# A change to a kernel

A Trainium2 kernel in Tile. Each change is traced through the code before it is run; then its result is given, and at the end why.

## The inputs

From the reference program:

~~~python
D_MODEL = 1024
BATCH = 1
SEQ = 512
DEPTH = 2
N_EVEN = (DEPTH + 1) // 2
N_ODD = DEPTH // 2
NORM_EPS = 1e-6
ROPE_THETA = 10000.0
NEG_INF = -1e30
DN_HEADS = 4
DN_HEAD_DIM = 128
DN_WIDTH = DN_HEADS * DN_HEAD_DIM
DN_CONV = 3
DN_CHUNK = 64
DN_COLS = 4 * DN_WIDTH + 4 * DN_HEADS
DIL_HEADS = 8
DIL_HEAD_DIM = 64
DIL_WIDTH = DIL_HEADS * DIL_HEAD_DIM
DIL_PATTERNS = ((128, 1), (512, 4), (2048, 16))
AB_IN = DN_COLS + 3 * DIL_WIDTH
AB_OUT = DN_WIDTH + DIL_WIDTH
RET_HEADS = 4
RET_KEY_DIM = 64
RET_VAL_DIM = 128
RET_QK = RET_HEADS * RET_KEY_DIM
RET_V = RET_HEADS * RET_VAL_DIM
RET_CHUNK = 64
RET_COLS = 2 * RET_QK + 2 * RET_V
HY_WIDTH = 512
HY_SHORT = 3
HY_EMB = 33
HY_ORDER = 64
HY_TARGET = 1e-2
HY_FAST = 0.3
HY_SLOW = 1.5
CD_IN = RET_COLS + 3 * HY_WIDTH
CD_OUT = RET_V + HY_WIDTH
D_FF = 2816
FFN_CONV = 3
kernel_name = 'bidir_hybrid_deltanet_dilated_retention_hyena'
f32 = jnp.float32
~~~

The reference program's inputs, by name, type and shape:

~~~text
x: float32 [1, 512, 1024]
norm_mix: float32 [2, 1024]
norm_ffn: float32 [2, 1024]
final_norm: float32 [1024]
ab_w_in: float32 [1, 1024, 3600]
dn_conv_w: float32 [1, 3, 1536]
dn_a_log: float32 [1, 2, 4]
dn_dt_bias: float32 [1, 2, 4]
dn_norm_w: float32 [1, 128]
ab_w_out: float32 [1, 1024, 1024]
cd_w_in: float32 [1, 1024, 3072]
ret_log_decay: float32 [1, 2, 4]
hy_conv_w: float32 [1, 3, 1536]
hy_conv_b: float32 [1, 1536]
hy_w1: float32 [1, 33, 64]
hy_b1: float32 [1, 64]
hy_f1: float32 [1, 64]
hy_w2: float32 [1, 64, 64]
hy_b2: float32 [1, 64]
hy_f2: float32 [1, 64]
hy_w3: float32 [1, 64, 1024]
hy_bias: float32 [1, 512]
cd_w_out: float32 [1, 1024, 1024]
ffn_w_in: float32 [2, 1024, 5632]
ffn_conv_w: float32 [2, 3, 2816]
ffn_conv_b: float32 [2, 2816]
ffn_w_out: float32 [2, 2816, 1024]
~~~

## The kernel

This version passes the check below. Parts that the changes do not touch are left out, as marked.

~~~python
import math
from contextlib import ExitStack
import numpy as np
import concourse.bass as bass
import concourse.tile as tile
from concourse import mybir
F32 = mybir.dt.float32
F32R = mybir.dt.float32r
AF = mybir.ActivationFunctionType
ALU = mybir.AluOpType
AX = mybir.AxisListType
PSUM = bass.MemoryType.PSUM
S = 512
D = 1024
DFF = 2816
NT = 4
# ... lines 17 to 19 left out
def host_constants():
# ... lines 21 to 39 left out
    cs = np.cos(th).astype(f32)
# ... lines 41 to 44 left out
    wf = np.full((128, 4), 2.0 / 1024, f32)
    wf[0, 0] = 1.0 / 1024
# ... lines 47 to 53 left out
    st = np.arange(511, dtype=f32) / f32(511)
    d0, d1 = f32(math.log(1e-2) / 1.5), f32(math.log(1e-2) / 0.3)
    dl = np.abs(np.concatenate([d0 * (f32(1) - st) + d1 * st, [d1]]).astype(f32))
    c["decay"] = np.exp((-tl[:, None] * dl[None, :]).astype(f32).astype(np.float64)).astype(f32)
    return c
def bc(ap, shape):
    return ap.to_broadcast(shape)
# ... lines 61 to 71 stand in the diff
            self.ss[t] = k.sm.tile([128, 4], F32, tag="ss", name="ss", bufs=8)
        jk = k.sm.tile([128, 512], F32, tag="jk", name="jk", bufs=1)
        k.nc.scalar.activation(jk, k.x[:, t, half * 512:half * 512 + 512], AF.Square, scale=1.0 / 32,
                               accum_out=self.ss[t][:, half:half + 1])
    def scale(self, t):
        k, ss = self.k, self.ss[t]
        nc = k.nc
        self.square(t, 1)
        nc.gpsimd.tensor_scalar(ss[:, 2:3], ss[:, 0:1], ss[:, 1:2], EPS, op0=ALU.add, op1=ALU.add)
        nc.gpsimd.tensor_tensor(ss[:, 3:4], ss[:, 2:3], k.mhalf[:, 0:1], op=ALU.pow)
        xn = k.xp.tile([128, D], F32, tag="xn", name="xn")
# ... lines 83 to 88 stand in the diff
        if self.h is None:
            self.h = [[k.big.tile([128, 4, S], F32R, tag="h", name=f"h{n}{g}") for g in range(2)] for n in "hl"]
        xn = self.xn[t]
        for g in range(2):
            pt = k.wk((128, 4, 128), "nt")
            for j in range(4):
                kk = 4 * g + j
                k.nc.tensor.transpose(pt[:, j, :], xn[:, kk * 128:kk * 128 + 128], k.ident)
            sl = slice(t * 128, t * 128 + 128)
            k.split(self.h[0][g][:, :, sl], self.h[1][g][:, :, sl], pt)
    def ht(self, k, sl=slice(0, S)):
        return [v[k // 4][:, k % 4, sl] for v in self.h]
class K:
    def __init__(self, ctx, tc, I):
        self.tc, self.nc, self.I = tc, tc.nc, I
        nc = self.nc
        pool = lambda n, b, **kw: ctx.enter_context(tc.tile_pool(name=n, bufs=b, **kw))
        self.cst = pool("cst", 1)
        self.big = pool("big", 4)
        self.wp = pool("wp", 2)
        self.yp = pool("yp", 4)
# ... lines 110 to 124 stand in the diff
        return self.ps.tile(list(shape), F32, tag="wk", name=nm)
    def split(self, hi, lo, src):
        self.nc.scalar.copy(hi, src)
        self.nc.vector.tensor_sub(lo, src, hi)
    def want_cols(self, w, c0, n=128):
        self.queue.append((w[:, c0:c0 + n].rearrange("(k p) c -> p k c", p=128), [128, KT, n]))
    def want_rows(self, w, r0, nk, c0=0):
        self.queue.append((w[r0:r0 + nk * 128, c0:c0 + 512].rearrange("(k p) c -> p k c", p=128), [128, nk, 512]))
    def fetch(self):
        src, shape = self.queue.pop(0)
        raw = self.wp.tile(shape, F32, tag="raw", name="raw", bufs=3)
# ... lines 136 to 142 stand in the diff
            self.fetch()
        return self.ready.pop(0)
    def mm3(self, out, a, b, start, stop):
        mm = self.nc.tensor.matmul
        mm(out, a[0], b[0], start=start, stop=False)
        mm(out, a[0], b[1], start=False, stop=False)
        mm(out, a[1], b[0], start=False, stop=stop)
    def proj_t(self, w, n, out, sl=slice(0, S)):
        for k in range(KT):
            self.mm3(out, (w[0][:, k, :], w[1][:, k, :]), n.ht(k, sl), k == 0, k == KT - 1)
    def first(self, n, left, cols):
        ws, accs = [], []
# ... lines 155 to 157 left out
        for half in range(2):
# ... lines 159 to 164 left out
    def proj_tok(self, n, out_fn, filler=None):
        accs = [self.acc(nm=f"pt{t}") for t in range(NT)]
        for c in range(4):
            w = self.get()
            for t in range(NT):
                for j in range(2):
                    kk = 2 * c + j
# ... lines 172 to 205 stand in the diff
                self.want_rows(w, r0 + j * 128, 2, half * 512)
    def conv3(self, out, ps, w, o, b=None):
        nc = self.nc
        w0, w1, w2 = [w[:, k:k + 1] for k in o]
        if b is None:
# ... lines 211 to 228 left out
    def rstd(self, ss, scale, eps, out):
        nc = self.nc
        t = self.sm.tile(list(ss.shape), F32, tag="rst", name="rst")
        nc.gpsimd.tensor_scalar(t, ss, scale, eps, op0=ALU.mult, op1=ALU.add)
        nc.gpsimd.tensor_tensor(out, t, self.mhalf[:, :ss.shape[1]], op=ALU.pow)
    def y_tiles(self):
        return [[self.yp.tile([128, 2, S], F32R, tag="y", name=f"y{n}{a}") for a in range(2)] for n in "hl"]
# ... lines 236 to 241 stand in the diff
            for f in range(g0, g1):
                self.want_cols(win, f * 128)
                self.want_cols(win, DFF + f * 128)
            self.want_out(wout, g0 * 128, g1 - g0)
    def ffn(self, l, norm, left, nxt):
        nc = self.nc
        NF = DFF // 128
        with ExitStack() as ctx:
            fp = ctx.enter_context(self.tc.tile_pool(name=f"ffn{l}", bufs=1))
            cw = self.ffn_cw[l]
            for g0, g1 in ((0, 12), (12, 22)):
                gh, gl = [], []
                for f in range(g0, g1):
# ... lines 255 to 262 left out
                    sl = fp.tile([128, S], F32, tag="sl", name="sl", bufs=2)
                    nc.scalar.activation(sl, c, AF.Silu)
                    nc.vector.tensor_mul(sl, up, sl)
                    hi = fp.tile([128, S], F32R, tag="ghi", name="ghi", bufs=12)
                    lo = fp.tile([128, S], F32R, tag="glo", name="glo", bufs=12)
# ... lines 268 to 274 stand in the diff
        self.ffn_cw = [self.rows_t(self.cst, [I["ffn_conv_w"][l].rearrange("k (f p) -> (k f) p", p=128),
                                              I["ffn_conv_b"][l].rearrange("(f p) -> f p", p=128)], f"ffncw{l}") for l in range(2)]
    def load_rope(self, pool):
        rope = pool.tile([128, 2, S], F32, name="rope")
        self.nc.sync.dma_start(rope, self.I["rope"])
        return rope
    def rope_split(self, pool, rope, ps, tag, bufs, scale=1.0):
# ... lines 282 to 290 left out
        hi = pool.tile([128, S], F32R, tag=tag + "h", name=tag + "h", bufs=bufs)
        lo = pool.tile([128, S], F32R, tag=tag + "l", name=tag + "l", bufs=bufs)
        self.split(hi, lo, t)
        return hi, lo
    def want_dilated(self):
# ... lines 296 to 301 left out
                for k in range(4):
                    self.want_rows(w, k * 256, 2, B0 + 1024)
# ... lines 304 to 310 stand in the diff
            dp = ctx.enter_context(self.tc.tile_pool(name="dil", bufs=1))
            rope = self.load_rope(dp)
# ... lines 313 to 323 left out
                st = self.sm.tile([128, 6], F32, tag="st", name="st", bufs=8)
# ... lines 325 to 336 left out
            def turn(p, i):
                for e in range(2):
                    tp = self.wk((128, 4, 128), "tp")
                    for j in range(4):
                        nc.tensor.transpose(tp[:, j, :], sm[p, i, e][:, j * 128:j * 128 + 128], self.ident)
                    t = dp.tile([128, 4, 128], F32, tag="pT", name="pT", bufs=4)
                    (V.tensor_copy if e else nc.scalar.copy)(t, tp)
                    pT[p, i, e] = t
# ... lines 345 to 361 left out
            for u in range(len(units) + 3):
                if u < len(units):
                    scores(*units[u])
                if 0 <= u - 2 < len(units):
                    turn(*units[u - 2])
                if 0 <= u - 3:
# ... lines 368 to 374 stand in the diff
        for which in (1, 0, 2):
            for h in range(4):
# ... lines 377 to 392 stand in the diff
            nc.tensor.transpose(bt[:, c, :], bs[:, c * 128:(c + 1) * 128], self.ident[:16, :16])
        T = lambda nm, sh=(128, 4, 8): dp.tile(list(sh), F32, name=nm)
# ... lines 395 to 402 left out
        V.tensor_scalar(e, e, 1.0, None, op0=ALU.add)
# ... lines 404 to 406 left out
        V.tensor_tensor(u, u, y, op=ALU.min)
        nc.scalar.activation(e, u, AF.Exp)
        nc.scalar.activation(row[:, 1, :], row[:, 1, :], AF.Exp)
        V.tensor_scalar(u, e, 1.0, None, op0=ALU.add)
        nc.scalar.activation(g, u, AF.Ln)
        V.tensor_scalar(u, u, -1.0, None, op0=ALU.add)
        V.tensor_scalar(g2, u, 0.0, None, op0=ALU.is_equal)
        V.tensor_tensor(u, u, g2, op=ALU.add)
        V.reciprocal(u, u)
        V.tensor_tensor(g2, g2, e, op=ALU.mult)
        V.tensor_tensor(e, e, u, op=ALU.mult)
        V.tensor_tensor(g, g, e, op=ALU.mult)
        V.tensor_tensor(g, g, g2, op=ALU.add)
        V.tensor_scalar(y, y, 0.0, None, op0=ALU.max)
        V.tensor_tensor(g, g, y, op=ALU.add)
# ... lines 422 to 431 left out
        self.eG = [eg[:, 32 * d:32 * d + 16].rearrange("p (c h) -> p c h", c=4) for d in range(2)]
        self.eR = [eg[:, 32 * d + 16:32 * d + 32].rearrange("p (c h) -> p c h", c=4) for d in range(2)]
        self.eT = eg[:, 64:96].rearrange("p (c d) -> p c d", c=4)
        self.neG = T("neG", (128, 2, 4, 4))
# ... lines 436 to 451 stand in the diff
            if which == 2:
                nc.scalar.copy(V_[:, :, h, :], tp)
                return
            ss = self.sm.tile([128, 4], F32, tag="dss", name="dss", bufs=2)
            for cc in range(4):
                jk = self.sm.tile([128, 128], F32, tag="jk2", name="jk2", bufs=1)
                nc.scalar.activation(jk, tp[:, cc, :], AF.Square, accum_out=ss[:, cc:cc + 1])
            r = self.sm.tile([128, 4, 1], F32, tag="dr", name="dr", bufs=2)
            self.rstd(ss, 1.0, 1e-6, r[:, :, 0])
# ... lines 461 to 539 stand in the diff
                        s_ = P[d][r, 4 * c:4 * c + 4, r]
                        if d == 0:
# ... lines 542 to 628 stand in the diff
                if st:
                    for d, c in enumerate(cs):
# ... lines 631 to 646 stand in the diff
                for d, c in enumerate(cs):
# ... lines 648 to 655 stand in the diff
                        for h in range(4):
# ... lines 657 to 663 stand in the diff
                            nc.tensor.matmul(sp[d][:, h, :], kd[:, h, :], vn[d][:, h, :], start=True, stop=True)
                        for h in range(4):
                            if st:
# ... lines 667 to 698 stand in the diff
            for s in range(2):
                self.want_cols(w, which * 256 + s * 128)
# ... lines 701 to 703 left out
    def retention(self, n, left):
        nc, I = self.nc, self.I
        V = nc.vector
        with ExitStack() as ctx:
            rp = ctx.enter_context(self.tc.tile_pool(name="ret", bufs=1))
# ... lines 709 to 732 left out
            def scores(h):
                q, k = qk[0, h // 2], qk[1, h // 2]
                r = slice(64 * (h % 2), 64 * (h % 2) + 64)
                for j in range(4):
                    sp = self.wk(nm="rsp")
                    self.mm3(sp, [a[r, j * 128:(j + 1) * 128] for a in k], [a[r, :] for a in q], True, True)
                    t = rp.tile([128, S], F32, tag=f"sd{j}", name=f"sd{j}", bufs=2)
                    o = 384 - 128 * j
# ... lines 741 to 747 stand in the diff
                    scores(h + 1)
                for i in range(4):
                    for j in range(4):
                        nc.tensor.matmul(O[i][:, h, :], sd[h, j][:, i * 128:(i + 1) * 128], v[:, j, h * 128:(h + 1) * 128], start=(j == 0), stop=(j == 3))
            Os = []
            for t in range(4):
# ... lines 754 to 763 stand in the diff
    def sin_layer(self, hp, o, ps, b, f):
        nc = self.nc
        V = nc.vector
        a = self.g2(hp, "sa")[:64]
        n = self.g2(hp, "sn")[:64]
        V.tensor_scalar(a, ps, b, f, op0=ALU.add, op1=ALU.mult)
# ... lines 770 to 773 left out
        c2 = math.floor((2 * math.pi - c1) * 2 ** 20) / 2 ** 20
# ... lines 775 to 780 left out
        nc, I = self.nc, self.I
        h2 = hp.tile([64, S], F32, name="h2")
        ws = hp.tile([64, 2, 512], F32, name="ws")
# ... lines 784 to 792 left out
        for i, nm in enumerate(("hy_b1", "hy_f1", "hy_b2", "hy_f2")):
# ... lines 794 to 796 left out
        ps = self.wk((64, S), "hm")
# ... lines 798 to 801 left out
        ps = self.wk((64, S), "hm")
# ... lines 803 to 810 left out
    def hyena(self, n):
        nc, I = self.nc, self.I
        V = nc.vector
        with ExitStack() as ctx:
            hp = ctx.enter_context(self.tc.tile_pool(name="hy", bufs=1))
# ... lines 816 to 819 left out
            wf = hp.tile([128, 4], F32, name="wf")
# ... lines 821 to 826 left out
            def turn(ct):
                tp = self.wk((128, 4, 128), "tp")
                for t in range(4):
                    nc.tensor.transpose(tp[:, t, :], u[:, ct, t * 128:(t + 1) * 128], self.ident)
                for a in range(2):
                    self.split(uh[a][:, :, ct * 128:(ct + 1) * 128], ul[a][:, :, ct * 128:(ct + 1) * 128], tp[:, 2 * a:2 * a + 2, :])
# ... lines 833 to 837 left out
                    v.append(tile_("tab", F32R))
                self.split(tab[i][0][k], tab[i][1][k], raw)
            for ct in range(4):
                for which in (2, 1, 0):
# ... lines 842 to 849 left out
                    elif which == 0:
                        turn(pend)
                        pend = None
                if ct == 0:
                    next(mlp)
                elif ct == 1:
                    hid, ws3 = next(mlp)
                else:
# ... lines 858 to 867 stand in the diff
                    ps = self.wk(nm="fp")
# ... lines 869 to 872 left out
                    self.split(hs[0][:, t, :], hs[1][:, t, :], dc)
                return [[x[:, t, :] for t in range(4)] for x in hs]
            H = []
            Hn = hp.tile([128, 512], F32, name="Hn")
# ... lines 877 to 890 stand in the diff
                    V.memset(Hi[0:1, 0, :], 0.0)
# ... lines 892 to 899 stand in the diff
                V.tensor_mul(b, vp, H[1][:, ft, :])
                nc.gpsimd.tensor_sub(a, a, b)
                c, d = self.xp.tile([128, S], F32, tag="xn", name="zc"), self.xp.tile([128, S], F32, tag="xn", name="zd")
                V.tensor_mul(c, vp, hb)
# ... lines 904 to 915 left out
            for ct in range(4):
                ps = self.acc(nm="yp")
                c = slice(ct * 128, ct * 128 + 128)
                for i, Zx in enumerate(Z):
                    for ft in range(4):
                        self.mm3(ps, [z[:, ft, c] for z in Zx], [tb[ft] for tb in tab[i]], i + ft == 0, i + ft == 4)
                t = self.xp.tile([128, S], F32, tag="xn", name="yt")
# ... lines 923 to 929 stand in the diff
    I, nc = k.I, k.nc
# ... lines 931 to 936 left out
    k.want_out(I["cd_w_out"][0], 0, 4)
# ... lines 938 to 962 stand in the diff
_INS = ['x', 'norm_mix', 'norm_ffn', 'final_norm', 'ab_w_in', 'dn_conv_w', 'dn_a_log', 'dn_dt_bias',
# ... lines 964 to 970 left out
    arrays, I = {}, {}
# ... lines 972 to 975 left out
        I[n] = nc.dram_tensor(f"in_{n}_dram", a.shape, mybir.dt.from_np(a.dtype), kind="ExternalInput").ap()
# ... lines 977 to 982 left out
~~~

## The check

Each version is built for the chip and then run in the instruction-level simulator with its race detector on. The run must end, and the outputs must be finite and agree with the reference within bounds. A version can fail by a data race, a semaphore race, a deadlock, NaN or inf, wrong values, a read of memory that it has not written, or a refusal by the build. The simulator fills memory that was never written with NaN and refuses most reads of bytes that still belong to an earlier tile. Tile gives a tile its slot at its first write; tiles of one tag take their slots in the order in which the code first writes them, while other ready work may be reordered; a deadlock over slots is found when the kernel is built.

## Change 1, to the kernel above

~~~diff
--- before.py
+++ after.py
@@ -61,11 +61,11 @@
 class Norm:
     out = None
     def __init__(self, k, src):
-        self.k = k
-        nc = k.nc
-        self.w = k.cst.tile([128, D], F32, tag="nrow", name="nrow")
-        nc.sync.dma_start(self.w, bc(src, [128, D]))
+        self.k, self.src = k, src
         self.ss, self.xn, self.h = {}, {}, None
+    def load(self):
+        self.w = self.k.cst.tile([128, D], F32, tag="nrow", name="nrow")
+        self.k.nc.sync.dma_start(self.w, bc(self.src, [128, D]))
     def square(self, t, half):
         k = self.k
         if half == 0:
@@ -83,6 +83,8 @@
         for h in range(2):
             sl = slice(h * 512, h * 512 + 512)
             nc.vector.scalar_tensor_tensor(xn[:, sl], k.x[:, t, sl], ss[:, 3:4], self.w[:, sl], op0=ALU.mult, op1=ALU.mult)
+            if self.out is not None:
+                nc.sync.dma_start(self.out[t * 128:t * 128 + 128, sl], xn[:, sl])
         self.xn[t] = xn
     def turn(self, t):
         k = self.k
@@ -110,15 +112,15 @@
         self.xp = pool("xp", 2)
         self.sm = pool("sm", 4)
         self.ps = pool("ps", 4, space=PSUM)
-        self.x = self.cst.tile([128, NT, D], F32, name="x")
         self.ident = self.cst.tile([128, 128], F32, name="ident")
         self.mhalf = self.cst.tile([128, 4], F32, name="mhalf")
         nc.sync.dma_start(self.ident, I["ident"])
         nc.vector.memset(self.mhalf, -0.5)
-        self.queue, self.ready = [], []
-    def load_x(self, x):
-        for t in range(NT):
-            self.nc.sync.dma_start(self.x[:, t, :], x[0, t * 128:(t + 1) * 128, :])
+        self.queue, self.ready, self.pool_lo = [], [], False
+    def new_x(self, nm="x"):
+        return self.cst.tile([128, NT, D], F32, tag="x", name=nm)
+    def load_x(self, t):
+        self.nc.sync.dma_start(self.x[:, t, :], self.I["x"][0, t * 128:(t + 1) * 128, :])
     def acc(self, shape=(128, 512), nm="acc"):
         return self.ps.tile(list(shape), F32, tag="acc", name=nm)
     def wk(self, shape=(128, 512), nm="wk"):
@@ -136,7 +138,8 @@
         self.nc.sync.dma_start(raw, src)
         hi = self.wp.tile(shape, F32R, tag="whi", name="whi", bufs=WB)
         lo = self.wp.tile(shape, F32R, tag="wlo", name="wlo", bufs=WB)
-        self.split(hi, lo, raw)
+        self.nc.scalar.copy(hi, raw)
+        (self.nc.gpsimd if self.pool_lo else self.nc.vector).tensor_tensor(lo, raw, hi, op=ALU.subtract)
         self.ready.append((hi, lo))
     def get(self):
         while self.queue and len(self.ready) < 2:
@@ -172,34 +175,47 @@
                     self.mm3(accs[t], n.ht(kk, slice(t * 128, t * 128 + 128)), (w[0][:, j, :], w[1][:, j, :]), kk == 0, kk == KT - 1)
         for t in range(NT):
             out_fn(t, accs[t])
+    def out_unit(self, ws, y, t, half, nxt=None, acc=None, k0=0, start=True):
+        if acc is None:
+            acc = self.acc(nm="oacc")
+        n = 2 * len(ws)
+        for j in range(n):
+            self.mm3(acc, y(k0 + j, t), [v[:, j % 2, :] for v in ws[j // 2]], start and j == 0, j == n - 1)
+        xs = self.x[:, t, half * 512:half * 512 + 512]
+        self.nc.vector.tensor_add(xs, acc, xs)
+        if nxt:
+            if half:
+                nxt.scale(t)
+            else:
+                nxt.square(t, 0)
+    def out_proj4(self, y, nxt=None, order=(0, 1, 2, 3), before={}):
+        if nxt:
+            nxt.load()
+        ws = [self.get() for _ in range(4)]
+        for i, t in enumerate(order):
+            before.get(i, lambda: None)()
+            for half in range(2):
+                self.out_unit(ws[2 * half:2 * half + 2], y, t, half, nxt)
+            if nxt and i and nxt.out is None:
+                nxt.turn(order[i - 1])
+        return [order[-1]]
     def out_proj(self, y, nk, nxt=None):
-        nc = self.nc
+        if nxt:
+            nxt.load()
         for half in range(2):
             accs = [self.acc(nm=f"oacc{t}") for t in range(NT)]
-            done = 0
-            while done < nk:
-                n = min(4, nk - done)
-                ws = [self.get() for _ in range(n // 2)]
-                last = done + n == nk
+            n = nk - 8 if half else nk - 2
+            for k0 in range(0, n, 2):
+                w = self.get()
                 for t in range(NT):
-                    for j in range(n):
-                        kk = done + j
-                        a = [v[kk][:, t * 128:t * 128 + 128] for v in y]
-                        self.mm3(accs[t], a, [v[:, j % 2, :] for v in ws[j // 2]], kk == 0, kk == nk - 1)
-                    if last:
-                        xs = self.x[:, t, half * 512:half * 512 + 512]
-                        nc.vector.tensor_add(xs, accs[t], xs)
-                        if nxt and half:
-                            nxt.scale(t)
-                            if nxt.out is not None:
-                                nc.sync.dma_start(nxt.out[t * 128:t * 128 + 128, :], nxt.xn[t])
-                            elif t >= 2:
-                                nxt.turn(t - 2)
-                done += n
-            if nxt and not half:
-                for t in range(NT):
-                    nxt.square(t, 0)
-        return [2, 3]
+                    for j in range(2):
+                        self.mm3(accs[t], y(k0 + j, t), [v[:, j, :] for v in w], k0 + j == 0, False)
+            ws = [self.get() for _ in range((nk - n) // 2)]
+            for t in range(NT):
+                self.out_unit(ws, y, t, half, nxt, accs[t], n, False)
+                if nxt and half and t and nxt.out is None:
+                    nxt.turn(t - 1)
+        return [3]
     def want_out(self, w, r0, nk):
         for half in range(2):
             for j in range(0, nk, 2):
@@ -236,6 +252,9 @@
     @staticmethod
     def y_list(yh, yl):
         return [[v[p // 2][:, p % 2, :] for p in range(4)] for v in (yh, yl)]
+    @staticmethod
+    def by_tile(y):
+        return lambda k, t: [v[k][:, t * 128:t * 128 + 128] for v in y]
     def want_ffn(self, l):
         win, wout = self.I["ffn_w_in"][l], self.I["ffn_w_out"][l]
         for g0, g1 in ((0, 12), (12, 22)):
@@ -268,7 +287,7 @@
                     self.split(hi, lo, sl)
                     gh.append(hi)
                     gl.append(lo)
-                r = self.out_proj((gh, gl), g1 - g0, nxt if g1 == NF else None)
+                r = self.out_proj(self.by_tile((gh, gl)), g1 - g0, nxt if g1 == NF else None)
         return r
     def load_ffn_consts(self):
         I = self.I
@@ -304,7 +323,7 @@
         for p in range(2, 4):
             self.want_cols(w, B0 + p * 128)
             self.want_cols(w, B0 + 512 + p * 128)
-    def dilated(self, n, left):
+    def dilated(self, n, left, tail):
         nc, I = self.nc, self.I
         V = nc.vector
         with ExitStack() as ctx:
@@ -368,7 +387,9 @@
                     pv(*units[u - 3])
                 if later and u in (0, 1, 4, 5):
                     project(*later.pop(0))
-            return self.y_list(yh, yl)
+                if tail and u >= 16:
+                    tail.pop(0)()
+            return self.by_tile(self.y_list(yh, yl))
     def want_delta(self):
         w = self.I["ab_w_in"][0]
         self.want_cols(w, 2048, 16)
@@ -377,16 +398,20 @@
                 self.want_cols(w, which * 512 + h * 128)
         for k in range(4):
             self.want_rows(w, k * 256, 2, 1536)
-    def w2(self, dp, nm, shape=(128, 4, 128)):
-        return dp.tile(list(shape), F32, tag="w2", name=nm, bufs=9)
+    def s2(self, nm):
+        n = len(self.scr)
+        self.scri = (self.scri + 1) % n
+        return self.scr[self.scri]
+    def s2h(self, nm):
+        return self.s2(nm).rearrange("p (a b) -> p a b", a=4)
+    def delta_first(self, n):
+        self.bap = self.acc((16, S), "bap")
+        self.proj_t(self.get(), n, self.bap)
     def gates(self, dp, n):
         nc, I = self.nc, self.I
         V = nc.vector
-        ba = self.get()
-        bp = self.acc((16, S), "bap")
-        self.proj_t(ba, n, bp)
-        bs = self.w2(dp, "bas", (128, S))[:16]
-        V.tensor_copy(bs, bp)
+        bs = self.s2("bas")[:16]
+        V.tensor_copy(bs, self.bap)
         yield
         bt = self.wk((128, 4, 16), "bat")
         for c in range(4):
@@ -436,16 +461,15 @@
         for d in range(2):
             V.tensor_scalar(self.neG[:, d], self.eG[d], -1.0, None, op0=ALU.mult)
         self.beta, self.g = beta, g
-    def delta_prep(self, dp, n):
+    def delta_prep(self, dp, n, K_, Q_, V_, Z_):
         nc, I = self.nc, self.I
         V = nc.vector
         cw = self.rows_t(dp, [I["dn_conv_w"][0].rearrange("k (f p) -> (k f) p", p=128)], "dncw")
-        Q_, K_, V_ = [dp.tile([128, 4, 4, 128], F32, name=x) for x in ("qtok", "ktok", "vtok")]
-        Z_ = dp.tile([128, 4, 512], F32, name="ztok")
         gates = self.gates(dp, n)
         next(gates)
-        pend = None
-        def turn(sl, which, h):
+        pend = []
+        def turn():
+            sl, which, h = pend.pop(0)
             tp = self.wk((128, 4, 128), "tp")
             for cc in range(4):
                 nc.tensor.transpose(tp[:, cc, :], sl[:, cc * 128:(cc + 1) * 128], self.ident)
@@ -461,79 +485,89 @@
             if which == 0:
                 nc.gpsimd.tensor_scalar(r, r, 128 ** -0.5, None, op0=ALU.mult)
             V.tensor_tensor((Q_, K_)[which][:, :, h, :], tp, bc(r, [128, 4, 128]), op=ALU.mult)
-        for i, (which, h) in enumerate([(w_, h_) for w_ in (1, 0, 2) for h_ in range(4)]):
+        def tile(which, h):
             f = which * 4 + h
             ap = self.acc(nm="ap")
             self.proj_t(self.get(), n, ap)
-            c = self.w2(dp, "c", (128, S))
+            c = self.s2("c")
             self.conv3(c, ap, cw, (f, 12 + f, 24 + f))
-            sl = self.w2(dp, "sl", (128, S))
-            nc.scalar.activation(sl, c, AF.Silu)
-            if pend:
-                turn(*pend)
-            pend = (sl, which, h)
-            if i in (1, 11):
+            nc.scalar.activation(c, c, AF.Silu)
+            pend.append((c, which, h))
+        for i, (which, h) in enumerate([(w_, h_) for w_ in (1, 0) for h_ in range(4)]):
+            tile(which, h)
+            if i:
+                turn()
+            if i in (1, 7):
                 next(gates, None)
-        zs = []
+        yield
+        for h in range(4):
+            tile(2, h)
+            turn()
+            yield
+        turn()
         self.proj_tok(n, lambda t, a: nc.scalar.activation(Z_[:, t, :], a, AF.Silu))
-        turn(*pend)
         for t in range(4):
             zv = Z_[:, t, :].rearrange("p (h e) -> p h e", h=4)
             nc.gpsimd.tensor_tensor(zv, zv, bc(self.dnw[:, None, :], [128, 4, 128]), op=ALU.mult)
-        return Q_, K_, V_, Z_
-    def deltanet(self, n, mid=None):
+        yield
+    def deltanet(self, n, yb, nxt):
         nc, I = self.nc, self.I
         V = nc.vector
         with ExitStack() as ctx:
             dp = ctx.enter_context(self.tc.tile_pool(name="dn", bufs=1))
+            scr = self.new_x("scr").rearrange("p a (b c) -> p (a b) c", b=2)
+            self.scr, self.scri = [scr[:, i] for i in range(6)], 0
             self.tri = dp.tile([128, 5, 128], F32, name="tri")
             nc.sync.dma_start(self.tri, I["tri"])
             self.ones = dp.tile([128, 128], F32, name="ones")
             nc.vector.memset(self.ones, 1.0)
             self.dnw = dp.tile([128, 128], F32, name="dnw")
             nc.sync.dma_start(self.dnw, bc(I["dn_norm_w"], [128, 128]))
-            mraw = self.w2(dp, "mraw", (128, 256)).rearrange("p (a b) -> p a b", a=2)
+            mraw = self.s2("mraw")[:, :256].rearrange("p (a b) -> p a b", a=2)
             nc.sync.dma_start(mraw, I["maskneg"])
             mneg = dp.tile([128, 2, 128], F32R, name="mneg")
             V.tensor_copy(mneg, mraw)
             identr = dp.tile([128, 128], F32R, name="identr")
             V.tensor_copy(identr, self.ident)
-            Qt, Kt, Vt, Zt = self.delta_prep(dp, n)
+            Qt, Kt, Vt = [dp.tile([128, 4, 4, 128], F32, name=x) for x in ("qtok", "ktok", "vtok")]
+            Zt = dp.tile([128, 4, 512], F32, name="ztok")
+            kT = dp.tile([128, 4, 4, 128], F32, name="kT")
+            P = [dp.tile([128, 16, 128], F32, name=f"P{d}") for d in range(2)]
+            Ai = [dp.tile([128, 2, 4, 128], F32, tag="ai", name=f"A{st}", bufs=4) for st in range(4)]
+            prep = self.delta_prep(dp, n, Kt, Qt, Vt, Zt)
+            next(prep)
             beta, g = self.beta, self.g
-            kT = dp.tile([128, 4, 4, 128], F32, name="kT")
-            P = [self.big.tile([128, 16, 128], F32, tag="h", name=f"P{d}") for d in range(2)]
-            Ai = [self.big.tile([128, 4, 4, 128], F32, tag="h", name=f"A{d}") for d in range(2)]
-            Bt = dp.tile([128, 32, 32], F32, tag="sub", name="Bt", bufs=3)
-            qTs, kks, kqs = {}, {}, {}
+            Bt = self.xp.tile([128, 32, 32], F32, tag="xn", name="Bt")
+            qTs, kks, kqs, gms = {}, {}, {}, {}
             def turn(c):
-                qTs[c] = self.w2(dp, "qT")
+                qTs[c] = self.s2h("qT")
                 for out, src in ((kT[:, c], Kt), (qTs[c], Qt)):
                     tp = self.wk((128, 4, 128), "tp")
                     for h in range(4):
                         nc.tensor.transpose(tp[:, h, :], src[:, c, h, :], self.ident)
                     nc.scalar.copy(out, tp)
             def products(c):
-                kkp, kqp = self.acc((128, 4, 128), "kkp"), self.acc((128, 4, 128), "kqp")
+                kkp, kqp = self.wk((128, 4, 128), "kkp"), self.wk((128, 4, 128), "kqp")
                 for h in range(4):
                     nc.tensor.matmul(kkp[:, h, :], kT[:, c, h, :], kT[:, c, h, :], start=True, stop=True)
                 for h in range(4):
                     nc.tensor.matmul(kqp[:, h, :], kT[:, c, h, :], qTs[c][:, h, :], start=True, stop=True)
-                kks[c], kqs[c] = self.w2(dp, "kk"), self.w2(dp, "kq")
+                kks[c], kqs[c] = self.s2h("kk"), qTs[c]
                 V.tensor_tensor(kks[c], kkp, bc(self.tri[:, 4:5, :], [128, 4, 128]), op=ALU.mult)
                 nc.scalar.copy(kqs[c], kqp)
             def decays(c):
                 for d in range(2):
-                    gm = self.w2(dp, "gm")
+                    gm = self.s2h("gm")
                     nc.gpsimd.tensor_tensor(gm, bc(self.tri[:, 2 * d + 1:2 * d + 2, :], [128, 4, 128]), bc(g[:, c, 4 * d:4 * d + 4, None], [128, 4, 128]), op=ALU.mult)
                     ps = self.wk((128, 4, 128), "dps")
                     nc.tensor.matmul(ps, identr, bc(mneg[:, d:d + 1, :], [128, 4, 128]), start=True, stop=False)
                     for h in range(4):
                         nc.tensor.matmul(ps[:, h, :], gm[:, h, :], self.tri[:, 2 * d, :], start=False, stop=(h == 3))
-                    dt = self.w2(dp, "dt")
+                    dt = gm
                     nc.scalar.activation(dt, ps, AF.Exp)
                     for h in range(4):
                         V.scalar_tensor_tensor(P[d][:, 4 * c + h, :], kks[c][:, h, :], beta[:, c, 4 * d + h:4 * d + h + 1], dt[:, h, :], op0=ALU.mult, op1=ALU.mult)
-                    nc.gpsimd.tensor_tensor(Ai[d][:, c], kqs[c], dt, op=ALU.mult)
+                    nc.gpsimd.tensor_tensor(Ai[3 - c if d else c][:, d], kqs[c], dt, op=ALU.mult)
                     for q in range(4):
                         r = slice(32 * q, 32 * q + 32)
                         o = Bt[r, 16 * d + 4 * c:16 * d + 4 * c + 4, :]
@@ -542,87 +576,104 @@
                             nc.scalar.copy(o, s_)
                         else:
                             V.transpose(o, s_)
-            turn(0)
             for c in range(4):
-                if c < 3:
-                    turn(c + 1)
+                turn(c)
+                next(prep)
                 products(c)
                 decays(c)
-            L = dp.tile([128, 32, 32], F32, tag="sub", name="L", bufs=3)
+            L = self.xp.tile([128, 32, 32], F32, tag="xn", name="L")
             V.transpose(L.rearrange("p a b -> p (a b)"), Bt.rearrange("p m s -> p s m"))
-            X = dp.tile([128, 32, 32], F32, tag="sub", name="X", bufs=3)
-            nc.gpsimd.memset(X, 0.0)
-            nc.gpsimd.memset(X.rearrange("p a b -> p (a b)")[:, 0:1024:33], 1.0)
-            tm = dp.tile([128, 256], F32, tag="subt", name="subt")
+            tm = dp.tile([128, 256], F32, name="tm")
+            X = scr[:, 6:8].rearrange("p a (b c) -> p (a b) c", c=32)
+            Xf = scr[:, 6:8].rearrange("p a b -> p (a b)")
+            nc.gpsimd.memset(Xf, 0.0)
+            nc.gpsimd.memset(Xf[:, 0:1024:33], 1.0)
+            self.pool_lo = True
+            next(prep)
             for j in range(31):
                 a, m = 31 - j, j + 1
                 t_ = tm[:, :a * m].rearrange("p (a b) -> p a b", a=a)
                 V.tensor_tensor(t_, bc(L[:, j + 1:, j:j + 1], [128, a, m]), bc(X[:, j:j + 1, :m], [128, a, m]), op=ALU.mult)
                 V.tensor_tensor(X[:, j + 1:, :m], X[:, j + 1:, :m], t_, op=ALU.subtract)
-            if mid:
-                mid()
-            Y1 = dp.tile([128, 32, 32], F32, tag="sub", name="Y1", bufs=3)
-            Y2 = dp.tile([128, 32, 32], F32, tag="sub", name="Y2", bufs=3)
+            Y1 = self.xp.tile([128, 32, 32], F32, tag="xn", name="Y1")
+            Y2 = self.xp.tile([128, 32, 32], F32, tag="xn", name="Y2")
             V.transpose(Y1.rearrange("p a b -> p (a b)"), X.rearrange("p a b -> p b a"))
-            V.transpose(Y2.rearrange("p a b -> p (a b)"), X.rearrange("p a b -> p a b"))
+            V.transpose(Y2.rearrange("p a b -> p (a b)"), Xf)
+            self.x = self.new_x()
+            for t in range(NT):
+                self.load_x(t)
+            self.pool_lo = False
+            wb = [self.get() for _ in range(4)]
+            units = [(t, half) for half in range(2) for t in range(NT)]
+            def fill():
+                t, half = units.pop(0)
+                self.out_unit(wb[2 * half:2 * half + 2], yb, t, half)
+            big = [self.big.tile([128, 4, S], F32, tag="h", name=f"s{i}") for i in range(4)]
+            self.scr = [big[i][:, j] for i in range(2) for j in range(4)] + [big[2][:, 0], big[2][:, 1]]
+            St = [big[2][:, 2 + d].rearrange("p (a b) -> p a b", a=4) for d in range(2)]
+            O = [big[3][:, c].rearrange("p (a b) -> p a b", a=4) for c in range(4)]
             Yu, Yv = (Y2, Y1), (Y1, Y2)
             blk = lambda b: slice(32 * b, 32 * b + 32)
             pairs = [(0, 0, 1), (0, 2, 3), (1, 1, 0), (1, 3, 2)]
-            T32 = self.w2(dp, "T32", (128, 16, 32))
+            T32 = self.s2("T32").rearrange("p (a b) -> p a b", a=16)
             ps = [self.wk((128, 16, 32), "m32") for _ in pairs]
             for m in range(16):
                 for (d, s, o), p in zip(pairs, ps):
                     nc.tensor.matmul(p[blk(o), m, :], P[d][blk(s), m, blk(o)], Yv[d][blk(s), :, 16 * d + m], start=True, stop=True, tile_position=(32 * s, 32 * o))
             for i, ((d, s, o), p) in enumerate(zip(pairs, ps)):
                 (V.tensor_copy if i % 2 else nc.scalar.copy)(T32[blk(o)], p[blk(o)])
-            ps = [self.acc((128, 16, 32), "m32b") for _ in pairs]
+            for q in range(4):
+                for d in range(2):
+                    (V.tensor_copy, nc.scalar.copy)[d](P[d][blk(q), :, blk(q)], Yu[d][blk(q), :, 16 * d:16 * d + 16].rearrange("p a m -> p m a"))
+            fill()
+            ps = [self.wk((128, 16, 32), "m32b") for _ in pairs]
             for m in range(16):
                 for (d, s, o), p in zip(pairs, ps):
                     nc.tensor.matmul(p[blk(s), m, :], T32[blk(o), m, :], Yu[d][blk(o), :, 16 * d + m], start=True, stop=True, tile_position=(32 * o, 32 * s))
-            for q in range(4):
-                for d in range(2):
-                    (nc.scalar.copy, nc.gpsimd.tensor_copy)[d](P[d][blk(q), :, blk(q)], Yu[d][blk(q), :, 16 * d:16 * d + 16].rearrange("p a m -> p m a"))
             for i, ((d, s, o), p) in enumerate(zip(pairs, ps)):
                 if i % 2:
                     V.tensor_scalar(P[d][blk(s), :, blk(o)], p[blk(s)], -1.0, None, op0=ALU.mult)
                 else:
                     nc.scalar.mul(P[d][blk(s), :, blk(o)], p[blk(s)], -1.0)
+            fill()
             half = lambda b: slice(64 * b, 64 * b + 64)
             vt = []
             for c in range(4):
-                v_ = self.w2(dp, "v64", (128, 4, 64))
+                v_ = self.s2("v64")[:, :256].rearrange("p (a b) -> p a b", a=4)
                 for d in range(2):
                     p = self.wk((128, 4, 128), "vp")
                     for h in range(4):
                         nc.tensor.transpose(p[:, h, :], P[d][:, 4 * c + h, :], self.ident)
                     (V.tensor_copy if d else nc.scalar.copy)(v_[half(d)], p[half(d), :, half(d)])
                 vt.append(v_)
-            T64 = dp.tile([128, 16, 64], F32, tag="sub", name="T64", bufs=3)
+            T64 = [self.s2("T64").rearrange("p (a b) -> p a b", a=8) for _ in range(2)]
             for c2 in range(2):
-                ps = [self.acc((128, 8, 64), "m64") for _ in range(2)]
+                ps = [self.wk((128, 8, 64), "m64") for _ in range(2)]
                 for m in range(8):
                     for d in range(2):
                         mm_ = 8 * c2 + m
                         nc.tensor.matmul(ps[d][half(1 - d), m, :], P[d][half(d), mm_, half(1 - d)], vt[mm_ // 4][half(d), mm_ % 4, :], start=True, stop=True, tile_position=(64 * d, 64 * (1 - d)))
                 for d in range(2):
-                    (V.tensor_copy if d else nc.scalar.copy)(T64[half(1 - d), 8 * c2:8 * c2 + 8, :], ps[d][half(1 - d)])
+                    (V.tensor_copy if d else nc.scalar.copy)(T64[c2][half(1 - d)], ps[d][half(1 - d)])
+            fill()
             for c2 in range(2):
                 ps = [self.wk((128, 8, 64), "m64b") for _ in range(2)]
                 for m in range(8):
                     for d in range(2):
                         mm_ = 8 * c2 + m
-                        nc.tensor.matmul(ps[d][half(d), m, :], T64[half(1 - d), mm_, :], P[d][half(1 - d), mm_, half(1 - d)], start=True, stop=True, tile_position=(64 * (1 - d), 64 * d))
+                        nc.tensor.matmul(ps[d][half(d), m, :], T64[c2][half(1 - d), m, :], P[d][half(1 - d), mm_, half(1 - d)], start=True, stop=True, tile_position=(64 * (1 - d), 64 * d))
                 for d in range(2):
                     o = P[d][half(d), 8 * c2:8 * c2 + 8, half(1 - d)]
                     if d:
                         V.tensor_scalar(o, ps[d][half(d)], -1.0, None, op0=ALU.mult)
                     else:
                         nc.scalar.mul(o, ps[d][half(d)], -1.0)
+            fill()
             U = P
-            Oh = [dp.tile([128, 2, 4, 128], F32, tag="sub", name=f"O{a}", bufs=3) for a in range(2)]
-            O = [Oh[c // 2][:, c % 2] for c in range(4)]
-            St = [dp.tile([128, 4, 128], F32, name=f"St{d}") for d in range(2)]
-            yh, yl = self.y_tiles()
+            ya = {}
+            def ya_tile(c):
+                ya[c] = dp.tile([128, 2, 4, 128], F32R, tag="ai", name=f"ya{c}", bufs=4)
+                return ya[c]
             for st in range(4):
                 cs = (st, 3 - st)
                 kp, rr, vn, qd, sp, op = {}, {}, {}, {}, {}, {}
@@ -631,16 +682,15 @@
                         kp[d] = self.wk((128, 4, 128), "kp")
                         for h in range(4):
                             nc.tensor.matmul(kp[d][:, h, :], kT[:, c, h, :], St[d][:, h, :], start=True, stop=True)
-                        rr[d] = self.w2(dp, "rr")
+                        rr[d] = self.s2h("rr")
                         for h in range(4):
                             V.scalar_tensor_tensor(rr[d][:, h, :], kp[d][:, h, :], self.neG[:, d, c, h:h + 1], Vt[:, c, h, :], op0=ALU.mult, op1=ALU.add)
                     for d, c in enumerate(cs):
-                        qs = self.w2(dp, "qs")
-                        nc.gpsimd.tensor_tensor(qs, Qt[:, c], bc(self.eG[d][:, c, :, None], [128, 4, 128]), op=ALU.mult)
+                        qd[d] = self.s2h("qd")
+                        nc.gpsimd.tensor_tensor(qd[d], Qt[:, c], bc(self.eG[d][:, c, :, None], [128, 4, 128]), op=ALU.mult)
                         qp = self.wk((128, 4, 128), "qp")
                         for h in range(4):
-                            nc.tensor.transpose(qp[:, h, :], qs[:, h, :], self.ident)
-                        qd[d] = self.w2(dp, "qd")
+                            nc.tensor.transpose(qp[:, h, :], qd[d][:, h, :], self.ident)
                         nc.scalar.copy(qd[d], qp)
                 else:
                     rr = {d: Vt[:, c] for d, c in enumerate(cs)}
@@ -648,8 +698,9 @@
                     vp = self.wk((128, 4, 128), "vnp")
                     for h in range(4):
                         nc.tensor.matmul(vp[:, h, :], U[d][:, 4 * c + h, :], rr[d][:, h, :], start=True, stop=True)
-                    vn[d] = self.w2(dp, "vn")
+                    vn[d] = self.s2h("vn")
                     V.tensor_tensor(vn[d], vp, bc(beta[:, c, 4 * d:4 * d + 4, None], [128, 4, 128]), op=ALU.mult)
+                fill()
                 for d, c in enumerate(cs):
                     op[d] = self.acc((128, 4, 128), "op")
                     if st:
@@ -657,7 +708,7 @@
                             nc.tensor.matmul(op[d][:, h, :], qd[d][:, h, :], St[d][:, h, :], start=(h == 0), stop=False)
                 if st < 3:
                     for d, c in enumerate(cs):
-                        kd = self.w2(dp, "kd")
+                        kd = self.s2h("kd")
                         nc.gpsimd.tensor_tensor(kd, Kt[:, c], bc(self.eR[d][:, c, :, None], [128, 4, 128]), op=ALU.mult)
                         sp[d] = self.wk((128, 4, 128), "sp")
                         for h in range(4):
@@ -667,32 +718,36 @@
                                 V.scalar_tensor_tensor(St[d][:, h, :], St[d][:, h, :], self.eT[:, c, 4 * d + h:4 * d + h + 1], sp[d][:, h, :], op0=ALU.mult, op1=ALU.add)
                         if not st:
                             V.tensor_copy(St[d], sp[d])
-                for d, c in enumerate(cs):
+                if st == 3:
+                    for c in (1, 2):
+                        self.gated_turn(O[c], ya_tile(c))
+                for d in ((1, 0) if st == 3 else (0, 1)):
+                    c = cs[d]
                     for h in range(4):
-                        nc.tensor.matmul(op[d][:, h, :], Ai[d][:, c, h, :], vn[d][:, h, :], start=(st == 0), stop=(st == 0 or h == 3))
+                        nc.tensor.matmul(op[d][:, h, :], Ai[st][:, d, h, :], vn[d][:, h, :], start=(st == 0), stop=(st == 0 or h == 3))
                     if st < 2:
                         nc.scalar.copy(O[c], op[d])
                     else:
                         V.tensor_tensor(O[c], op[d], O[c], op=ALU.add)
-                if st >= 2:
-                    for c in sorted(cs, reverse=(st == 3)):
-                        self.gated_out(O, Zt, yh, yl, c)
-            return self.y_list(yh, yl)
-    def gated_out(self, O, Z, yh, yl, c):
+                        self.gated_norm(O[c], Zt, c)
+            return self.out_proj4(lambda k, t: [ya[t][:, x, k, :] for x in range(2)], nxt, (1, 2, 0, 3),
+                                  {1: lambda: self.gated_turn(O[0], ya_tile(0)), 2: lambda: self.gated_turn(O[3], ya_tile(3))})
+    def gated_norm(self, O, Z, c):
         nc = self.nc
         ss = self.sm.tile([128, 4], F32, tag="dss", name="dss", bufs=2)
         for h in range(4):
             jk = self.sm.tile([128, 128], F32, tag="jk2", name="jk2", bufs=1)
-            nc.scalar.activation(jk, O[c][:, h, :], AF.Square, accum_out=ss[:, h:h + 1])
+            nc.scalar.activation(jk, O[:, h, :], AF.Square, accum_out=ss[:, h:h + 1])
         r = self.sm.tile([128, 4], F32, tag="dr", name="dr", bufs=2)
         self.rstd(ss, 1.0 / 128, EPS, r)
         for h in range(4):
-            nc.vector.scalar_tensor_tensor(O[c][:, h, :], O[c][:, h, :], r[:, h:h + 1], Z[:, c, h * 128:(h + 1) * 128], op0=ALU.mult, op1=ALU.mult)
+            nc.vector.scalar_tensor_tensor(O[:, h, :], O[:, h, :], r[:, h:h + 1], Z[:, c, h * 128:(h + 1) * 128], op0=ALU.mult, op1=ALU.mult)
+    def gated_turn(self, O, y):
+        nc = self.nc
         tp = self.wk((128, 4, 128), "tp")
         for h in range(4):
-            nc.tensor.transpose(tp[:, h, :], O[c][:, h, :], self.ident)
-        for a in range(2):
-            self.split(yh[a][:, :, c * 128:(c + 1) * 128], yl[a][:, :, c * 128:(c + 1) * 128], tp[:, 2 * a:2 * a + 2, :])
+            nc.tensor.transpose(tp[:, h, :], O[:, h, :], self.ident)
+        self.split(y[:, 0], y[:, 1], tp)
     def want_retention(self):
         w = self.I["cd_w_in"][0]
         for which in range(2):
@@ -741,7 +796,6 @@
                     V.tensor_mul(t, sp, gen[:, h, o:o + 512])
                     sd[h, j] = t
             scores(0)
-            self.proj_tok(n, lambda t, a: nc.scalar.activation(Z[:, t, :], a, AF.Silu))
             O = [self.acc((128, 4, 128), f"ro{t}") for t in range(4)]
             for h in range(4):
                 if h < 3:
@@ -754,10 +808,16 @@
                 o = rp.tile([128, 4, 128], F32, tag=f"sd{t}", name=f"ros{t}", bufs=2)
                 (V.tensor_copy if t % 2 else nc.scalar.copy)(o, O[t])
                 Os.append(o)
-            yh, yl = self.y_tiles()
+            self.proj_tok(n, lambda t, a: nc.scalar.activation(Z[:, t, :], a, AF.Silu))
+            y = {}
+            def turn(t):
+                y[t] = self.yp.tile([128, 2, 4, 128], F32R, tag="y", name=f"yc{t}")
+                self.gated_turn(Os[t], y[t])
             for t in range(4):
-                self.gated_out(Os, Z, yh, yl, t)
-            return self.y_list(yh, yl)
+                self.gated_norm(Os[t], Z, t)
+            turn(0)
+            turn(1)
+            self.out_proj4(lambda k, t: [y[t][:, x, k, :] for x in range(2)], before={1: lambda: turn(2), 2: lambda: turn(3)})
     @staticmethod
     def g2(hp, nm, dt=F32):
         return hp.tile([128, S], dt, tag="g2", name=nm, bufs=G2)
@@ -858,10 +918,11 @@
                     for k in range(4):
                         table(ct - 2, k)
             uu = self.y_list(uh, ul)
-            def dft(out, i, ft, src):
-                f = slice(ft * 128, ft * 128 + 128)
+            def dft(outs, src):
                 for t in range(4):
-                    self.mm3(out, [v[t][:, f] for v in tab[i]], [v[t] for v in src], t == 0, t == 3)
+                    for out, i, ft in outs:
+                        f = slice(ft * 128, ft * 128 + 128)
+                        self.mm3(out, [v[t][:, f] for v in tab[i]], [v[t] for v in src], t == 0, t == 3)
             def filt(i):
                 hs = [self.big.tile([128, 4, S], F32R, tag="h", name=f"hs{i}{x}") for x in "hl"]
                 for t in range(4):
@@ -877,14 +938,14 @@
             hss = [filt(0), filt(1)]
             for i in range(2):
                 Hi = hp.tile([128, 4, 512], F32, name=f"H{i}")
+                ps = [self.acc(nm="hps") for _ in range(4)]
+                dft([(ps[ft], i, ft) for ft in range(4)], hss[i])
                 for ft in range(4):
-                    ps = self.acc(nm="hps")
-                    dft(ps, i, ft, hss[i])
-                    nc.scalar.activation(Hi[:, ft, :], ps, AF.Copy, scale=wf[:, ft:ft + 1])
+                    nc.scalar.activation(Hi[:, ft, :], ps[ft], AF.Copy, scale=wf[:, ft:ft + 1])
                 H.append(Hi)
                 if i == 0:
                     ps = self.acc(nm="hps")
-                    dft(ps, 1, 0, hss[0])
+                    dft([(ps, 1, 0)], hss[0])
                     nc.gpsimd.tensor_copy(Hn, Hi[:, 0, :])
                     nc.scalar.activation(Hn[0:1, :], ps[0:1, :], AF.Copy, scale=wf[0:1, 0:1])
                 else:
@@ -892,8 +953,7 @@
             Z = [[self.big.tile([128, 4, S], F32R, tag="h", name=f"z{i}{x}") for x in "hl"] for i in range(2)]
             for ft in range(4):
                 up, vp = self.acc(nm="ur"), self.acc(nm="us")
-                dft(up, 0, ft, uu)
-                dft(vp, 1, ft, uu)
+                dft([(up, 0, ft), (vp, 1, ft)], uu)
                 hb = Hn if ft == 0 else H[0][:, ft, :]
                 a, b = tile_("za"), tile_("zb")
                 V.tensor_mul(a, up, H[0][:, ft, :])
@@ -923,7 +983,7 @@
                 V.scalar_tensor_tensor(t, u[:, ct, :], cw[:, 48 + ct:49 + ct], ps, op0=ALU.mult, op1=ALU.add)
                 V.tensor_mul(t, t, x0[:, ct, :])
                 self.split(yh[ct // 2][:, ct % 2, :], yl[ct // 2][:, ct % 2, :], t)
-            return self.y_list(yh, yl)
+            return self.by_tile(self.y_list(yh, yl))
 WB = 4
 G2 = 18
 def body(k, out):
@@ -938,25 +998,27 @@
     k.want_hyena()
     k.want_out(I["cd_w_out"][0], 512, 4)
     k.want_ffn(1)
-    k.load_x(I["x"])
     n = Norm(k, I["norm_mix"][0:1, :])
+    k.x = k.new_x()
+    k.load_x(0)
+    n.load()
+    for t in range(1, NT):
+        k.load_x(t)
     for t in range(NT):
         n.square(t, 0)
         n.scale(t)
         if t >= 1:
             n.turn(t - 1)
+    yb = k.dilated(n, [3], [lambda: k.delta_first(n)])
     k.load_ffn_consts()
-    yb = k.dilated(n, [3])
     m = Norm(k, I["norm_ffn"][0:1, :])
-    ya = k.deltanet(n, lambda: k.out_proj(yb, 4))
-    left = k.out_proj(ya, 4, m)
+    left = k.deltanet(n, yb, m)
     n = Norm(k, I["norm_mix"][1:2, :])
     left = k.ffn(0, m, left, n)
-    yc = k.retention(n, left)
-    k.out_proj(yc, 4)
+    k.retention(n, left)
     yd = k.hyena(n)
     m = Norm(k, I["norm_ffn"][1:2, :])
-    left = k.out_proj(yd, 4, m)
+    left = k.out_proj4(yd, m)
     n = Norm(k, I["final_norm"][None, :])
     n.out = out
     k.ffn(1, m, left, n)
~~~

### Trace

1. Hunks in order.
- Norm: `load()` split from the constructor (tag `nrow`, pool `cst`, one slot); the final output DMA goes out per half.
- K: `x` becomes a tag in `cst` (one slot) through `new_x`; `load_x` takes `t`; flag `pool_lo`.
- `fetch`: `lo` on gpsimd or vector.
- `out_unit`, `out_proj4`, rewritten `out_proj`; `by_tile`.
- `dilated`: argument `tail`, called at `u >= 16`.
- Delta: `w2` removed; ring `s2` over `scr` (six slots, later ten); `bap` in an `acc` bank; prep becomes a generator.
- Delta tiles: P moves to `dn`, A to tag `ai`, Bt/L/Y1/Y2 to tag `xn`, O/St/scratch to tag `h`; `fill()` calls; `gated_norm`/`gated_turn`.
- Retention: `proj_tok` moved, `y` per token tile. Hyena: `dft` over a list. Body reordered.

2. Norm weights. `nrow` has one slot, and each `load()` comes after the previous norm's last `scale`. The body calls `n.load()`; the others load in `out_proj4` or `out_proj` when `nxt` is given. Every `scale` therefore has a `self.w`. The final norm writes `self.out[..., sl]` from `xn[:, sl]` right after the vector write, and both halves leave. Closed.

3. The three tenants of tag `x`. The first `x` is last read by `n.scale(3)`. `scr` is first written by the `mraw` DMA, later in the code. The second `x` is first written by `load_x` after `V.transpose(Y2..., Xf)`. Does any `scr` slice live on past that? `X` is slots 6 and 7 and its last readers are Y1 and Y2; `self.scr` is rebound to `big` before `T32`. No later reader, and no cycle.

4. The ring of six is one tile, so a slice overwritten too early would give wrong values, not an allocation wait. `scri` starts at 0. mraw takes 1 and bas 2. The eight tiles take 3,4,5,0,1,2,3,4. `bas` (2) is read at `i == 1`, when only 3 and 4 have been handed out; slot 2 returns at i=5. After i=7 `pend` holds slot 4.
- c=0: qT 5, tile 0, then `turn()` pops 4; kk 1, gm 2 and 3.
- c=1: qT 4, tile 5, pop 0; kk 0, gm 1, 2. Slot 5 held `kqs[0]`, finished in `decays(0)`.
- c=2: qT 3, tile 4, pop 5; kk 5, gm 0, 1.
- c=3: qT 2, tile 3, pop 4; kk 4, gm 5, 0. The last `turn()` pops 3, untouched.

A pending slice is popped just after five further allocations, and the sixth would reuse it. It fits exactly.

5. In-place reuse: `activation(c, c, Silu)` is elementwise. `kqs[c] = qTs[c]` is overwritten by a copy of `kqp` after the matmuls that read it. `dt = gm` is written by Exp after the matmuls that read gm. `qd` is copied back from `qp` after its transposes. Each is an ordinary write after read on a tracked tile.

6. Generator trips: first `next(prep)` stops after K and Q, with the third `next(gates)` at i=7, so beta and g exist. Four calls do the V tiles, each before `products(c)`; the sixth does the last `turn`, `proj_tok` and the Z scaling, ending at its final `yield`. No StopIteration. V_ is first read in the state loop, Z_ in `gated_norm`.

7. Ring of ten, from scri=0: T32 1, v64 2 to 5, T64 6 and 7, st=0 vn 8, 9 and kd 0, 1. st=1: rr 2,3, qd 4,5, vn 6,7, kd 8,9. st=2: rr 0,1, qd 2,3, vn 4,5, kd 6,7. st=3: rr 8,9, qd 0,1, vn 2,3. Nothing is overwritten inside its stage. T32 is 16*32, T64 8*64, v64 256: all fit 512. All four blocks of T32 are written by the four pairs (o = 1, 3, 0, 2).

8. Ai index: `Ai[3 - c if d else c][:, d]` is written and `Ai[st][:, d]` read, with c=st for d=0 and c=3-st for d=1. They agree. `ya` takes tag `ai` in order 1, 2, 0, 3; Ai[0] to Ai[2] finish before st=3, and Ai[3] before the `out_proj4` call, where ya0 and ya3 are made. ya0 is made at i=1 and used at i=2; ya3 at i=2 and used at i=3. O[1], O[2] are normed at st=2 and turned at st=3.

9. Tag `h`, four slots. `big` replaces n.h after `proj_tok`, its last reader. Then `nxt.turn(1)` at i=1 writes all four of m's h tiles, while `big[3]` (O) is still read by `gated_turn(O[3])` at i=2, later in the code. Does this close a cycle? The fourth h tile waits for O[3]'s transposes. Those need a `wk` bank (four slots, only the blocked `pt` pinned), O[3] itself and ya3's slot, all free of h. They do not need xn: the third `xn` waits for `turn(1)`, but `gated_turn(O[3])` stands ahead of it. Ready work may be reordered past the blocked `lo` write, so no cycle.

10. Weights: `get` keeps one ahead, so `wb` of four plus a fifth fetch with WB=4 makes the fifth hi wait for half 0's four fills, coded later. Those fills need only x, yb and acc, so they run. In `out_proj4` the ninth waits for the last unit likewise. `fill()` is called 2+2+4=8 times for eight units. Tile counts for `out_proj`: nk=12 gives 5+1 and 2+4; nk=10 gives 4+1 and 1+4, matching `want_out`. Fetch order: V weights before z, z before `wb`, as queued by the printed part of `want_delta`; body lines 931 to 936 are left out.

11. PSUM: `bap` pins one acc from the tail to `bas`; the `pv` lines are left out, but three remain. m32 and m32b take four wk each, one bank per pair, so different row tiles keep apart as the Trainium skill's PSUM page requires. `op` takes two acc, plus one per fill. Hyena holds four hps, and the extra one waits for the copies. `out_unit` continues `accs[t]` with start False and stops on its last j. gpsimd's new `lo` reads only SBUF, so the PSUM ban on that engine does not apply.

12. `tail` runs at u=16 only if the loop is that long; units are (p, i) pairs over four and four by the names `sm[p, i, e]`, giving 19 trips, though the list itself is left out.

13. Space in `dn`: before, 18+24+8+8+12+4+1 = 75 KiB in named large tiles; after, 24+8+8+16+16+1 = 73. Tags in `x`, `h`, `xn`, `y` keep their sizes. No growth.

14. xn slots: Bt, L, then Y1 after Bt's last read by L's transpose, Y2 after L's last read in the 31-trip loop. Then m's xn after m32b and the P diagonal copies. The diagonal copies write blocks that the first m32 matmuls do not read. Retention: y[2] made at i=1, y[3] at i=2; Os copied out of acc before `proj_tok` takes the four banks.

15. `left` is now [3], with m's tiles 1, 2 and 0 turned by then; `dilated` was already given [3].

16. No fault was found. The riskiest access is the fourth m.h write against O in `big[3]`; `2: lambda: self.gated_turn(O[3], ya_tile(3))` depends on nothing from h and so closes it. A pass is forecast, with residual doubt about slots.

Verdict before the run: it passes the check (chance of passing: 80 in 100).

### Result

The version produced NaN or inf.

~~~text
NonfiniteError: dt.float32@s3_2589_set+384:[[2048, 128], [1, 128]]_acted has 16384 nonfinite elements, 100%
~~~

## Trying a fix

The message names tile s3, which is `big[3]`: rows of 2048, and offset 384 with 128 columns is head 3 of `O[0]`, all 16384 values bad. The `Square` in `gated_norm` reads that slice. The first `next(prep)` stops after `i == 7`, where `turn()` has popped Q head 2; Q head 3 is still in `pend`. The changed loop runs `turn(c)` before `next(prep)`, so at c=0 it transposes `Qt[:, 0, 3, :]` before anything writes it. What it reads there goes through `qTs[0]`, `kqp` and `kqs[0]` into head 3 of `Ai[0][:, 0]` and `Ai[3][:, 1]`, the two that feed `O[0]`. Q head 3 must be written before its first transpose. Advancing prep first does this, keeps the delayed pop and leaves the final `turn()` an entry; an extra pop before the first yield would empty `pend` for it.

~~~diff
--- before.py
+++ after.py
@@ -578,6 +578,6 @@
                             V.transpose(o, s_)
             for c in range(4):
+                next(prep)
                 turn(c)
-                next(prep)
                 products(c)
                 decays(c)
~~~

Prep now pops Q head 3 before `turn(0)` reads it. Recounting the ring of six: the V tiles take 5, 4, 3, 2; qT takes 0, 5, 4, 3; kk takes 1, 0, 5, 4; the gm pairs are 2-3, 1-2, 0-1, 5-0. Each pending slice is popped before its slot returns, and the last stays untouched. Weight order and space do not change. The risk is a later fault that this one hid, in slots or left-out lines, so a pass is likely. Chance of passing: 85 in 100.

The patched version passed the check.

The pass confirms that Q head 3 was the fault: the patch cures it. It was not run on a chip. The patch orders a little more than the fault needs: chunk 0's transposes of K and of Q heads 0 to 2, and from c=1 on all of `turn(c)`, now stand behind one more V tile in the code, though only Q head 3's pop was missing. No other printed loop reads `Kt` or `Qt` ahead of its pop. The slot changes were not tested singly.

## Why change 1 failed

The rule comes from the code and the stated check: a read must stand after the write that fills its bytes. `tile(which, h)` only appends to `pend`, and a head reaches `Qt` at a later `turn()`. Before the change every pop ran before `delta_prep` returned. By the code, a chip would transpose leftover SBUF bytes and give wrong values there (not run).

The trace in hindsight. Step 6 went wrong: "first `next(prep)` stops after K and Q". It took the loop's end to mean that Q was complete, and asked whether beta and g exist and where V_ and Z_ are first read, but not where Q_ is.

Step 4 already held the contradiction: "After i=7 `pend` holds slot 4", and for c=0 "qT 5, tile 0, then `turn()` pops 4". Slot 4 is Q head 3, and qT, which reads `Qt`, stands before that pop.

Step 4's "just after five further allocations" is also false as a general count: Q head 3 is popped after two (5, 0), and V head 3, after the c loop, after three (4, 5, 0). No slice is clobbered, so its conclusion stands. Step 10's "the last unit" is inexact: the ninth `hi` needs the slot of `ws[0]`, whose last reader is half 0 of the last tile, the seventh of eight units. Step 16's "No fault was found" falls with step 6, and its "depends on nothing from h" is too wide: `O[3]` lies in `big[3]`, a tile of tag `h`; what holds is that this turn needs none of m's h tiles.

To carry over. When a preparation routine with a one-behind pending list becomes a generator, list at each `yield` which items are still pending, and check that no read before the next `next()` needs one of them.
